# A change to a kernel

A Trainium2 kernel in Tile. Each change is traced through the code before it is run; then its result is given, and at the end why.

## The inputs

From the reference program:

~~~python
D_MODEL = 1024
BATCH = 1
SEQ = 2048
DEPTH = 1
PLE_DIM = 256
D_MIX = D_MODEL
W_GRP = D_MIX // 4
N_HEADS_GRP = 4
HEAD_DIM = W_GRP // N_HEADS_GRP
GMLP_CHUNK = 128
RGLRU_CONV = 4
RGLRU_C = 8.0
HGRN_CHUNK = 64
POOL_WINDOWS = (2, 4, 8, 16)
D_FF = 2816
FFN_CONV = 3
EPS = 1e-6
COLS_A = 2 * W_GRP
COLS_B = 2 * W_GRP
COLS_C = 4 * W_GRP
COLS_D = W_GRP
OFF_B = COLS_A
OFF_C = OFF_B + COLS_B
OFF_D = OFF_C + COLS_C
D_PROJ = OFF_D + COLS_D
kernel_name = "hymba_style_gmlp_rglru_hgrn2_pool_hybrid"
~~~

The reference program's inputs, by name, type and shape:

~~~text
x: float32 [1, 2048, 1024]
p: float32 [1, 1, 2048, 256]
norm1_g: float32 [1, 1024]
w_in: float32 [1, 1024, 2304]
a_ln_g: float32 [1, 256]
a_ln_b: float32 [1, 256]
a_ws: float32 [1, 4, 128, 128]
a_bs: float32 [1, 4, 128]
b_conv_w: float32 [1, 4, 256]
b_conv_b: float32 [1, 256]
b_wa: float32 [1, 4, 64, 64]
b_ba: float32 [1, 256]
b_wx: float32 [1, 4, 64, 64]
b_bx: float32 [1, 256]
b_lam: float32 [1, 256]
c_lb: float32 [1, 256]
c_norm_g: float32 [1, 64]
d_w: float32 [1, 4, 64, 64]
d_scale: float32 [1, 256]
w_out: float32 [1, 1024, 1024]
norm2_g: float32 [1, 1024]
w_up: float32 [1, 1024, 5632]
ffn_conv_w: float32 [1, 3, 5632]
ffn_conv_b: float32 [1, 5632]
w_down: float32 [1, 2816, 1024]
norm3_g: float32 [1, 1024]
w_pe: float32 [1, 256, 1024]
w_pg: float32 [1, 1024, 1024]
final_g: float32 [1024]
~~~

## The kernel

This version passes the check below. Parts that the changes do not touch are left out, as marked.

~~~python
import itertools
from contextlib import ExitStack
from types import SimpleNamespace
import numpy as np
import concourse.bass as bass
import concourse.tile as tile
from concourse import mybir
from concourse.masks import make_identity
from concourse._compat import with_exitstack
F32 = mybir.dt.float32
F32R = mybir.dt.float32r
BF16 = mybir.dt.bfloat16
# ... lines 13 to 16 left out
P = 128
D = 1024
KD = 8
C = 512
NT = 4
FF = 2816
NJ = FF // P
EPS = 1e-6
ZCOL = dict(f0=1280, f1=1408, q0=1024, q1=1152, xb0=512, xb1=640, d0=2048, d1=2176,
            gb0=768, gb1=896, g0=1792, g1=1920, u0=0, u1=128)
ZB = list(ZCOL)
W_Z = {n: i for i, n in enumerate(ZB)}
W_IV = 14
W_OUT = W_IV + 4
W_UP = W_OUT + 8
W_DN = W_UP + 2 * NJ
W_PG = W_DN + NJ
W_PE = W_PG + 8
W_ALL = W_PE + 2
CN = {}
_n = 0
for _name, _w in (("g1", 8), ("g2", 8), ("g3", 8), ("cw", 8), ("cb", 2), ("ba", 2), ("bx", 2), ("lam", 2),
                  ("clb", 2), ("cng", 1), ("ds", 2), ("lg", 2), ("lb", 2), ("fg", 8), ("fw", 132), ("fb", 44)):
    CN[_name] = _n
    _n += _w
NCOL = _n
NK = NJ // 2
AB11, AB12, AB22, AB21, AT2, AT1 = range(6)
DOWN = ("P1", "P6", "P7", "P5", "P3", "P4", "P2", "P2")
@with_exitstack
def trunk(ctx: ExitStack, tc: tile.TileContext, x, pT, wpk, cols, bd, wsT, bsr, masks, invd, out):
    nc = tc.nc
    V, S, G, T = nc.vector, nc.scalar, nc.gpsimd, nc.tensor
    NCH = x.shape[0]
    cst = ctx.enter_context(tc.tile_pool(name="cst", bufs=1))
    sm = ctx.enter_context(tc.tile_pool(name="sm", bufs=2))
    wp = ctx.enter_context(tc.tile_pool(name="wp", bufs=2))
    pm = ctx.enter_context(tc.tile_pool(name="pm", bufs=2, space=PSUM))
    pa = ctx.enter_context(tc.tile_pool(name="pa", bufs=4, space=PSUM))
    px = ctx.enter_context(tc.tile_pool(name="px", bufs=2, space=PSUM))
# ... lines 57 to 62 stand in the diff
    mhalf = cst.tile([P, 32], F32, tag="mhalf", name="mhalf")[:, :16]
    G.memset(mhalf, -0.5)
    ones = cst.tile([P, P], F32, tag="ones", name="ones")
    V.memset(ones, 1.0)
    onesr = cst.tile([P, P], F32R, tag="onesr", name="onesr")
    V.tensor_copy(onesr, ones)
    def cc(name, i=0, n=1):
        return col[:, CN[name] + i:CN[name] + i + n]
    ctx.enter_context(tc.manual_schedule(engines={nc.tensor.engine}))
    order = []
    for c in range(NCH):
        order += [W_Z[n] for n in ("f0", "f1", "q0", "q1")] + [W_IV + i for i in range(4)]
        order += [W_Z[n] for n in ("xb0", "xb1", "d0")]
# ... lines 76 to 81 stand in the diff
    for c in range(NCH):
        order += [W_PG + hf * 4 + kp for hf in range(2) for kp in range(4)]
    order = order[:-4]
    wq, wr, hks, NX = [], [], [], []
    wpos = [0, 0, 0]
    def w_new():
        return wp.tile([P, D], F32, tag="wr", name="wr", bufs=3)
    def w_raw(i, parts=1):
        raw = w_new()
        w = D // parts
        for n in range(parts):
            nc.sync.dma_start(raw[:, n * w:(n + 1) * w], wpk[i, :, n * w:(n + 1) * w])
        return raw
    def w_part(*src):
        raw = w_new()
        for n, (i, h) in enumerate(src):
            nc.sync.dma_start(raw[:, n * C:(n + 1) * C], wpk[i, :, h * C:(h + 1) * C])
        return raw
    def d_load(p, kk):
        r0, r1 = W_DN + 2 * kk, W_DN + 2 * kk + 1
        return dict(P1=lambda: [w_part((r0, 1))], P2=lambda: [w_part((r0, 0))], P4=lambda: [w_part((r1, 1))],
                    P5=lambda: [w_raw(r1)], P7=lambda: [w_part((r0, 1), (r1, 0))],
                    P6=lambda: [w_raw(r1), w_part((r0, 1))], P3=lambda: [w_raw(r1), w_raw(r0)])[p]()
    def d_left(p, t):
        a, a2 = t[0][:, :C], t[0][:, C:]
        if p in ("P5", "P6", "P3"):
            V.tensor_tensor(a, a, a2, op=ALU.add)
        if p == "P7":
            V.tensor_tensor(a, a, a2, op=ALU.subtract)
        if p == "P6":
            V.tensor_tensor(a, a, t[1][:, :C], op=ALU.subtract)
        if p == "P3":
            b = t[1][:, :C]
            V.tensor_tensor(b, b, t[1][:, C:], op=ALU.add)
            V.tensor_tensor(a, b, a, op=ALU.subtract)
        hi, lo = w_tile(name="wh")[:, :C], w_tile(name="wl")[:, :C]
        S.activation(hi, a, AF.Copy)
        V.tensor_tensor(lo, a, hi.bitcast(F32), op=ALU.subtract)
# ... lines 120 to 126 stand in the diff
        wpos[0] += 1
    def w_tile(dt=F32R, name="wh"):
        return wp.tile([P, D], dt, tag=name, name=name, bufs=4)
    def w_hl(raw, parts=1, eng=None):
        hi, lo = w_tile(name="wh"), w_tile(name="wl")
        w = D // parts
        for i in range(parts):
            S.activation(hi[:, i * w:(i + 1) * w], raw[:, i * w:(i + 1) * w], AF.Copy)
        for i in range(parts):
            sl = slice(i * w, (i + 1) * w)
            (eng or V).tensor_tensor(lo[:, sl], raw[:, sl], hi[:, sl].bitcast(F32), op=ALU.subtract)
        return hi, lo
    def w_up(g, v):
        H = D // 2
        a11, a12, a21, a22 = g[:, :H], g[:, H:], v[:, :H], v[:, H:]
        x1 = w_hl(g)
        sa = hks[1].tile([P, D], F32, tag="sw", name="sa", bufs=1)
        s2, s1 = sa[:, :H], sa[:, H:]
        V.tensor_tensor(s1, a21, a22, op=ALU.add)
        V.tensor_tensor(s2, s1, a11, op=ALU.subtract)
        x2 = w_hl(sa)
        V.tensor_tensor(s2, a12, s2, op=ALU.subtract)
        V.tensor_tensor(s1, a11, a21, op=ALU.subtract)
        hl = [hks[1].tile([P, H], F32R, tag=t, name=t, bufs=1) for t in ("w5h", "w5l")]
# ... lines 151 to 173 stand in the diff
    def w_ahead(eng=None):
        def ready():
            n = wpos[1]
            if n == len(order):
                return False
            u = is_up(n)
            return n < wpos[2] + (2 if u else 3) and (not u or len(hks) > 1)
        while ready():
            w_load_to(wpos[1] + 1)
            w_split(eng)
        n = wpos[1]
        w_load_to(n + (1 if is_up(n) else 2))
    def w_next(expect):
        w_ahead()
        return w_take(expect)
    def w_take(expect):
        wpos[2] += 1
        i, hi, lo = wq.pop(0)
        assert i == expect, (i, expect)
        return hi, lo
    def hkt(name):
        return hks[0].tile([P, C], F32R, tag="hk", name=name)
    def split(src, name, eng=None, mk=None):
        mk = mk or hkt
        hi = mk(name + "h")
        S.activation(hi, src, AF.Copy)
        lo = mk(name + "l")
        (eng or G).tensor_tensor(lo, src, hi.bitcast(F32), op=ALU.subtract)
        return hi, lo
    def block_k(ps, w, hT, k, terms=((1, 0), (0, 1), (0, 0))):
        ks = slice(k * P, (k + 1) * P)
        for i, (a, b) in enumerate(terms):
            T.matmul(ps, w[a][:, ks], hT[k][b], start=(k == 0 and i == 0), stop=(k == KD - 1 and i == 2))
    def block(wi, hT):
        wh, wl = w_next(wi)
        ps = pm.tile([P, C], F32, tag="mm", name="mm")
        for k in range(KD):
            block_k(ps, (wh, wl), hT, k)
        return ps
    def moving(acc, wi, act, first, last, tokens=False, ts=slice(0, C)):
        mul4(acc, w_next(wi), act, first, last, tokens, ts)
    def mul4(acc, w, act, first, last, tokens=False, ts=slice(0, C)):
        wh, wl = w
        for i in range(4):
            for k in range(2):
                ah, al = (a[:, ts] for a in act[k])
                f, l = first and k == 0, last and k == 1
                sl = slice(i * P, (i + 1) * P)
                if tokens:
                    wsl = slice(k * C, (k + 1) * C)
                    T.matmul(acc[i], al[:, sl], wh[:, wsl], start=f, stop=False)
                    T.matmul(acc[i], ah[:, sl], wl[:, wsl], start=False, stop=False)
                    T.matmul(acc[i], ah[:, sl], wh[:, wsl], start=False, stop=l)
                else:
                    wsl = slice(k * C + i * P, k * C + (i + 1) * P)
                    T.matmul(acc[i][:, ts], wl[:, wsl], ah, start=f, stop=False)
                    T.matmul(acc[i][:, ts], wh[:, wsl], al, start=False, stop=False)
                    T.matmul(acc[i][:, ts], wh[:, wsl], ah, start=False, stop=l)
    def acc4(n=NT):
        return [pa.tile([P, C], F32, tag="acc", name="acc") for _ in range(n)]
    def acc2():
        return [pm.tile([P, C], F32, tag="mm", name="mm") for _ in range(2)]
    banks = itertools.cycle((0, 0, 0, 0, 1, 1, 0, 0, 0, 0, 1, 1))
    def acc6():
        return [(pm.tile([P, C], F32, tag="mm", name="mm") if next(banks) else
                 pa.tile([P, C], F32, tag="acc", name="acc")) for _ in range(4)]
    def acc8():
        return acc2() + acc4() + [px.tile([P, C], F32, tag="mx", name="mx") for _ in range(2)]
    def n_new(nsum, rb, tmp, diag, hl=None):
        t = nsum()
        return SimpleNamespace(sum=t, sums=[t], hl=hl, hls=None, rbt=rb, tmp=tmp, diag=diag, n=0, rtag="rs", late=False)
    def n_sq(N, xb, pool=False):
        sq = N.tmp() if N.n else N.sum
        if pool:
            G.tensor_tensor(sq, xb, xb, op=ALU.mult)
# ... lines 249 to 253 left out
    def n_split(N, eng=None):
        N.hls = split(N.sum, "ns", eng, N.hl)
    def n_ss(N, whole=False, eng=None):
        nt = N.sums[0].shape[1] // P
        ps = px.tile([P, C], F32, tag="mx", name="mx")
        ms = sm.tile([P, 16], F32, tag="ms", name="ms")[:, :nt]
        if N.hls:
            for i, t in enumerate(N.hls):
                T.matmul(ps, onesr, t, start=(i == 0), stop=(i == 1))
            dg = N.tmp().rearrange("p (a b) -> p a b", a=nt)
            V.tensor_tensor(dg, ps.rearrange("p (a b) -> p a b", a=nt),
                            ident.unsqueeze(1).broadcast_to([P, nt, P]), op=ALU.mult)
            V.tensor_reduce(ms, dg, axis=mybir.AxisListType.X, op=ALU.add)
            V.tensor_scalar(ms, ms, 1.0 / D, EPS, op0=ALU.mult, op1=ALU.add)
        else:
            for i in range(nt):
                for t in N.sums:
                    T.matmul(ps[:, i:i + 1], t[:, i * P:(i + 1) * P], ones[:, 0:1], start=(t is N.sums[0]),
                             stop=(t is N.sums[-1]))
            V.tensor_scalar(ms, ps[:, :nt], 1.0 / D, EPS, op0=ALU.mult, op1=ALU.add)
        N.r = sm.tile([P, nt], F32, tag=N.rtag, name="rs", bufs=NCH if N.rtag == "rx" else 2)
        G.tensor_tensor(N.r, ms, mhalf[:, :nt], op=ALU.pow)
        if not N.late:
            n_diag(N, whole, eng)
    def n_diag(N, whole=False, eng=None, tag="r"):
# ... lines 279 to 291 left out
        V.tensor_tensor(rl, r, rh.bitcast(F32), op=ALU.subtract)
        N.d = [(onesr, diag(rh.bitcast(F32), V, F32R)), (onesr, diag(rl, eng or G, F32R))]
    def n_rb(N, psum=False):
        n = N.d[0][1].shape[1]
        ps = px.tile([P, C], F32, tag="mx", name="mx")[:, :n]
        for i, (o, d) in enumerate(N.d):
            T.matmul(ps, o, d, start=(i == 0), stop=(i == len(N.d) - 1))
        N.rb = ps
        if not psum:
            N.rb = N.rbt()[:, :n]
            S.activation(N.rb, ps, AF.Copy)
    def rb_pair(pr, rbp, nd):
        for i in range(2):
            N = NX[2 * pr + i]
            N.diag = nd
            N.rbt = lambda i=i: rbp[:, i]
            n_diag(N, False, V, "rx")
            n_rb(N)
        return rbp
    def n_gain(N, xb, gname, k):
        a = N.tmp()
        V.scalar_tensor_tensor(a, xb, cc(gname, k), N.rb, op0=ALU.mult, op1=ALU.mult)
        return a
    def n_out(N, xb, gname, k, hkt=None, eng=None):
        return split(n_gain(N, xb, gname, k), "hT", eng, hkt)
    def gained(ps, g, name):
        hi = hkt(name + "h")
        S.activation(hi, ps, AF.Identity, scale=g)
        lo = hkt(name + "l")
        V.scalar_tensor_tensor(lo, ps, g, hi.bitcast(F32), op0=ALU.mult, op1=ALU.subtract)
        return hi, lo
    with ExitStack() as st:
        hk = st.enter_context(tc.tile_pool(name="hk", bufs=28))
# ... lines 325 to 375 left out
        def n_new1(tag="qk"):
            sr = mt("s4", "nl", [P, 2, 16 + C])
            ta = mt("s2", "na", [P, 2, 16 + C])
            tb = mt(tag, "nb")
            tmp = itertools.cycle([ta[:, 0, :C], ta[:, 1, :C], tb[:, 0], tb[:, 1]])
            dg = iter([mt(f"kg{i}", "nd", [P, C], dt=F32R) for i in range(2)])
            hl = iter(())
            if tag == "qk":
                t = mt("xc", "ns", dt=F32R)
                hl = iter([t[:, 0], t[:, 1]])
            return n_new(lambda: sr[:, 0, :C], lambda: sr[:, 1, :C], lambda: next(tmp), lambda dt: next(dg),
                         lambda name: next(hl))
        def c_f(st, fb, ps=None):
# ... lines 389 to 397 left out
        def c_q(st, fb, ps=None):
# ... lines 399 to 474 left out
                ps = pa.tile([P, 2, 2, P], F32, tag="acc", name="acc")
# ... lines 476 to 482 left out
                pkv = pa.tile([P, 2, 2, P], F32, tag="acc", name="acc")
# ... lines 484 to 500 left out
                pso = pa.tile([P, 2, 2, P], F32, tag="acc", name="acc")
# ... lines 502 to 650 left out
                ps = pa.tile([P, C], F32, tag="acc", name="acc")
# ... lines 652 to 681 left out
        def d_in(st, fb):
# ... lines 683 to 696 left out
            lo, up = hs(0), hs(1)
# ... lines 698 to 714 left out
                ps = pa.tile([P, C], F32, tag="acc", name="acc")
                bdmm(ps, 4 + fb, st.ps[fb])
                st.mix[6 + fb] = gained(ps, cc("ds", fb), "mx")
        with tc.manual_schedule(engines={nc.vector.engine, nc.scalar.engine}):
# ... lines 719 to 732 left out
            psf = [pa.tile([P, C], F32, tag="acc", name="acc") for _ in range(2)]
# ... lines 734 to 762 left out
            def scaled(i, ps):
                zs[i] = half("zs")
                V.tensor_tensor(zs[i], ps, N.rb, op=ALU.mult)
# ... lines 766 to 770 left out
            psq.append(block(W_Z["q1"], u1))
# ... lines 772 to 774 left out
            h1 += [n_out(N, xs0[k], "g1", k, eng=V) for k in (2, 3)]
# ... lines 776 to 781 left out
            for h in range(4):
                G.affine_select(out=ws[:, h, :], in_=ws[:, h, :], pattern=[[1, P]], compare_op=ALU.is_ge, fill=0.0,
                                base=0, channel_multiplier=-1)
        bds = [c1.tile([P, 6 * P], F32R, tag=t, name=t) for t in ("bdh", "bdl")]
        S.activation(bds[0], bdr, AF.Copy)
        G.tensor_tensor(bds[1], bdr, bds[0].bitcast(F32), op=ALU.subtract)
        carry = SimpleNamespace(hb=halo_b, hprev=hprev, hd=halo_d)
        sidx = [0]
        for c in range(NCH):
            if c:
# ... lines 792 to 794 left out
                n_ss(NX[c - 1])
# ... lines 796 to 800 left out
            for i, blk in enumerate(blocks):
# ... lines 802 to 830 left out
            more = c + 1 < NCH
# ... lines 832 to 842 left out
            if not more:
                dg = itertools.cycle((0, 1))
                def rb0(i):
                    NX[i].diag = lambda dt: mt(f"kg{next(dg)}", "nd", [P, C], dt=dt)
                    n_diag(NX[i], False, V, "rx")
                    n_rb(NX[i], True)
                steps += [lambda: rb0(0), lambda: rb0(1)]
            if more:
                steps += [lambda: n_ss(N), lambda: n_rb(N)]
                steps += [lambda ks=ks: h1.extend([n_out(N, xs[k], "g1", k) for k in ks])
                          for ks in ((0, 1), (2, 3), (4, 5), (6,), (7,))]
            NX.append(n_new(lambda: sm.tile([P, C], F32, tag="xsum", name="xsum", bufs=1), None, lambda: half("xsq"), None))
            NX[c].rtag, NX[c].late = "rx", True
            for hf in range(2):
                acc = acc4() if hf == 0 else acc2() + acc4(2)
                for i, kp in enumerate((3, 1, 2, 0)):
                    moving(acc, W_OUT + hf * 4 + kp, st.mix[2 * kp:2 * kp + 2], kp == 3, kp == 0)
                    if steps:
                        steps.pop(0)()
                for i in range(4):
                    k = hf * 4 + i
                    xo = xp.tile([P, C], F32, tag="xo", name="xo", bufs=4)
                    nc.sync.dma_start(xo, x[c, :, k])
                    V.tensor_tensor(xo, xo, acc[i], op=ALU.add)
                    nc.sync.dma_start(x1d[c, :, k], xo)
                    n_sq(NX[c], xo)
    with ExitStack() as st:
        c2 = st.enter_context(tc.tile_pool(name="c2", bufs=1, reuse_waits="tile"))
        c3 = st.enter_context(tc.tile_pool(name="c3", bufs=1, reuse_waits="tile"))
        hks.append(c2)
        st.enter_context(tc.manual_schedule(engines={nc.sync.engine}))
        NP = NCH // 2
        hal = c3.tile([P, 2 * NJ, 2], F32, tag="hal", name="hal")
        G.memset(hal, 0.0)
        def At(name, shape=(P, 2, C), dt=F32):
            return c3.tile(list(shape), dt, tag="A", name=name, bufs=6)
        def Ht(name, shape=(P, 2, C), dt=F32):
            return c2.tile(list(shape), dt, tag="hx", name=name, bufs=28)
        def tt(name, dt=F32, tag="t", bufs=4):
            return c2.tile([P, C], dt, tag=tag, name=name, bufs=bufs)
        def gt(name, dt=F32):
            return tt(name, dt, "g", 8)
        def nd(dt):
            return tt("nd", dt)
        def n_new2():
            return n_new(lambda: gt("nsum"), lambda: gt("rb"), lambda: tt("nt"), nd, lambda name: tt(name, F32R))
        def hl2(src, mk, eng=None, name="h"):
            hi = mk(name + "h", dt=F32R)
            S.activation(hi, src, AF.Copy)
            lo = mk(name + "l", dt=F32R)
            (eng or V).tensor_tensor(lo, src, hi.bitcast(F32), op=ALU.subtract)
            return hi, lo
        def halves(hl):
            return [tuple(t[:, i] for t in hl) for i in range(2)]
        def load_p(c):
            raw = At("pr")
            nc.sync.dma_start(raw, pT[:, :, c * C:(c + 1) * C])
            hi, lo = [[gt("p", F32R) for _ in range(2)] for _ in range(2)]
            for k in range(2):
# ... lines 902 to 918 stand in the diff
        def h2_rows(pr, kb):
            rows = []
            for k in (kb, kb + 4):
                r = At("hr")
# ... lines 923 to 947 stand in the diff
            for kb in range(4):
                ks = slice(kb * P, (kb + 1) * P)
                for n, (a, b) in enumerate(((1, 0), (0, 1), (0, 0))):
                    T.matmul(ps, w[a][:, ks], h[kb][b], start=(first and kb == 0 and n == 0),
                             stop=(last and kb == 3 and n == 2), skip_group_check=True)
        def acc1():
            return pa.tile([P, C], F32, tag="acc", name="acc")
        t1s = {}
        def up_blocks(j, w, ops, pend, cg, cv, halo, lt, rt):
            a = pm.tile([P, C], F32, tag="mm", name="mm")
            prod(a, w["A11"], ops["B11"], True, False)
            halo(cg, 0, S.activation(cg[:, lt], a, AF.Copy))
            if pend:
                pend()
            b = acc1()
            prod(b, w["A12"], ops["B21"], True, True)
            V.tensor_tensor(cg[:, lt], cg[:, lt], b, op=ALU.add)
            prod(a, w["S2"], ops["T2"], False, False)
            S.activation(cg[:, rt], a, AF.Copy)
            e = acc1()
            prod(e, w["S1"], ops["T1"], True, False)
            prod(a, w["S3"], ops["T3"], False, True)
            halo(cv, 1, S.activation(cv[:, lt], a, AF.Copy))
            V.tensor_tensor(cv[:, rt], cv[:, lt], e, op=ALU.add)
            c = acc1()
# ... lines 973 to 980 stand in the diff
            cg, cv = rows
            lt, rt = slice(2, 2 + C), slice(2 + C, 2 + 2 * C)
            def halo(r, e, after):
                with tc.issue_after(after.ins):
                    S.activation(r[:, :2], hal[:, 2 * j + e], AF.Copy)
# ... lines 986 to 991 stand in the diff
                seven = ((a, "A11", "B11"), (b, "A12", "B21"), (f, "S4", "B22"), (c, "A22", "T4"), (a2, "S2", "T2"),
                         (e, "S1", "T1"), (a3, "S3", "T3"))
                for kb in range(4):
                    ks = slice(kb * P, (kb + 1) * P)
                    for ps, l, h in seven:
# ... lines 997 to 1002 stand in the diff
                V.tensor_tensor(cg[:, rt], cg[:, lt], a2, op=ALU.add)
                V.tensor_tensor(cv[:, lt], cg[:, rt], a3, op=ALU.add)
                V.tensor_tensor(cg[:, lt], cg[:, lt], b, op=ALU.add)
                V.tensor_tensor(cv[:, rt], cv[:, lt], e, op=ALU.add)
                V.tensor_tensor(cv[:, lt], cv[:, lt], c, op=ALU.add)
                V.tensor_tensor(cg[:, rt], cg[:, rt], e, op=ALU.add)
                V.tensor_tensor(cg[:, rt], cg[:, rt], f, op=ALU.add)
            else:
                a, e = up_blocks(j, w, ops, pend, cg, cv, halo, lt, rt)
            def conv(r, e):
                ch = j + e * NJ
                w0, w1, w2 = (cc("fw", t * 44 + ch) for t in range(3))
                if pr + 1 < NP:
                    G.tensor_copy(hal[:, 2 * j + e], r[:, 2 * C:])
                y = At("y", (P, 2 * C))
                S.activation(y, r[:, 2:], AF.Identity, bias=cc("fb", ch), scale=w2)
# ... lines 1019 to 1030 stand in the diff
                l, r = yg[:, :C], yg[:, C:]
                t = tt("ts")
                if j < NK:
                    V.tensor_tensor(t, r, l, op=ALU.subtract)
                    t1s[kk] = t
                    st = ((AB11, l), (AB12, r), (AT1, t))
                else:
                    V.tensor_tensor(t, r, t1s.pop(kk), op=ALU.subtract)
# ... lines 1039 to 1044 stand in the diff
            nc.sync.dma_start(t, x1d[X.c, :, 2 * i:2 * i + 2])
            X.xt.append(t)
            X.xs += [t[:, e] for e in range(2)]
        RIGHT = dict(P1=(AB11,), P2=(AB21,), P3=(AB22,), P4=(AB21, AT2), P5=(AT1,), P6=(AT2,), P7=(AB22, AB12))
        def d_right(p, kk, q=None):
            src = [At("ar") for _ in RIGHT[p]]
            for t, o in zip(src, RIGHT[p]):
                if q is None:
                    nc.sync.dma_start(t, actd[kk, :, o])
                else:
                    nc.sync.dma_start(t[:, 0], actd[kk, :, o, q])
            if q is None:
                if len(src) > 1:
                    V.tensor_tensor(src[0], src[0], src[1], op=ALU.subtract)
                return halves(hl2(src[0], Ht, V, "a"))
            t = Ht("a1", dt=F32R)
            S.activation(t[:, 0], src[0][:, 0], AF.Copy)
            V.tensor_tensor(t[:, 1], src[0][:, 0], t[:, 0].bitcast(F32), op=ALU.subtract)
            return [(t[:, 0], t[:, 1])]
        def d_prod(p, accs, qs, first, last, sides=()):
            sides = list(sides)
            for kk in range(NK):
                cur = ahead.pop(0)
                d_ahead()
                w = w_next((p, kk))
                for n, q in enumerate(qs):
                    for i in range(4):
                        for m, (a, b) in enumerate(((1, 0), (0, 1), (0, 0))):
# ... lines 1073 to 1080 left out
        def d_ahead():
            while len(ahead) < 3:
                e = next(rights, None)
                if e is None:
                    break
                ahead.append(d_right(*e))
        def add(X, k, ps):
            V.tensor_tensor(X.xs[k], X.xs[k], ps, op=ALU.add)
        def down(Xs):
# ... lines 1090 to 1092 left out
            def acc():
# ... lines 1094 to 1100 left out
            a = acc()
# ... lines 1102 to 1108 left out
            a = acc()
# ... lines 1110 to 1113 left out
            a = acc()
# ... lines 1115 to 1118 left out
            side = [lambda: None, lambda: n_ss(Xs[1].N), lambda: None, lambda: n_rb(Xs[1].N), lambda: None,
                    lambda: n_ss(Xs[3].N), lambda: None, lambda: n_rb(Xs[3].N)]
# ... lines 1121 to 1133 left out
        def h3_piece(X, kp, mk=At):
            a = At("h3")
            for e in range(2):
                V.scalar_tensor_tensor(a[:, e], X.xs[2 * kp + e], cc("g3", 2 * kp + e), X.N.rb, op0=ALU.mult, op1=ALU.mult)
            return halves(hl2(a, mk, name="h3"))
# ... lines 1139 to 1142 left out
        def load_pe(X, k):
            t = At("pl")
            for e in range(2):
                nc.sync.dma_start(t[:, e], ppd[X.c, k + e])
            return t
        pieces = iter([(c, kp) for c in (1, 3, 0, 2) for kp in range(4)])
        def h3_next():
            e = next(pieces, None)
            if e is not None:
                Xs[e[0]].h3.append(h3_piece(Xs[e[0]], e[1], Ht))
        def gates(X, mh, sides):
            pl = [load_pe(X, mh * 4), load_pe(X, mh * 4 + 2)]
            acc = acc6()
            for kp in range(4):
                moving(acc, W_PG + mh * 4 + kp, X.h3[kp], kp == 0, kp == 3)
# ... lines 1158 to 1161 left out
            for i in range(4):
                k = mh * 4 + i
                t = tt("tg")
                S.activation(t, acc[i], AF.Tanh, scale=0.5)
                gate(X.xs[k], t, pl[i // 2][:, i % 2], lambda xv: n_sq(X.NF, xv))
        outs = []
        def fin(X, N, ks, ts=slice(0, C), later=False):
            for k in ks:
                for e in range(2):
                    xv = X.xt[k][:, e, ts]
                    V.scalar_tensor_tensor(xv, xv, cc("fg", 2 * k + e), N.rb, op0=ALU.mult, op1=ALU.mult)
                outs.append((out[X.c, :, 2 * k:2 * k + 2, ts], X.xt[k][:, :, ts]))
            if not later:
                fin_out()
        def fin_out():
            while outs:
                nc.sync.dma_start(*outs.pop(0))
        js = [j + e * NK for j in range(NK) for e in range(2)]
        nothing = lambda: None
        def get_p(pr, i):
            pts[2 * pr + i] = load_p(2 * pr + i)
        pts = {}
        rows = h2_rows(0, 0)
# ... lines 1185 to 1214 stand in the diff
        down(Xs)
        P0 = None
        for c in (1, 3, 0):
            X = Xs[c]
            X.NF = n_new2()
            s0 = [nothing, nothing, nothing, lambda P0=P0: n_ss(P0.NF)] if P0 else []
            s1 = [nothing, lambda P0=P0: n_rb(P0.NF), lambda P0=P0: fin(P0, P0.NF, range(4), later=True)] if P0 else []
            if c == 1:
                s0 = [lambda: sums(2, range(4)), lambda: n_ss(Xs[0].N), lambda: sums(2, range(4, 8)), lambda: n_rb(Xs[0].N)]
                s1 = [lambda: n_split(Xs[2].N, V), nothing, lambda: n_ss(Xs[2].N), nothing]
            if c == 3:
                s0[0] = lambda: n_rb(Xs[2].N)
            if c == 0:
                s0[1] = fin_out
            gates(X, 0, s0)
            gates(X, 1, s1)
            n_split(X.NF, V)
            P0 = X
# ... lines 1233 to 1235 left out
        def w_stay(i):
            raw = w_raw(W_PG + 4 + i)
            wt.extend(halves(hl2(raw.rearrange("p (a b) -> p a b", a=2), Ht, V, "wt")))
        s0 = [lambda: w_stay(0), lambda: w_stay(1), lambda: (w_stay(2), w_stay(3), fin_out()), lambda: n_ss(P0.NF)]
# ... lines 1240 to 1247 left out
        acc = acc2() + acc4(2)
        for ti in range(2):
            ts = slice(ti * 256, ti * 256 + 256)
            sums = [NF.sum[:, ts]]
            NT_ = SimpleNamespace(sums=sums, hls=None, rbt=NF.rbt, diag=NF.diag, rtag="rs", late=False)
            def sq(xv):
                t = NF.tmp()[:, ts]
                S.activation(t, xv, AF.Square)
                if ti and i == 3:
                    sums.append(t)
                else:
                    V.tensor_tensor(sums[0], sums[0], t, op=ALU.add)
            for i in range(4):
                for k in range(KD):
                    sl = slice(i * P, (i + 1) * P)
                    for j, (a, b) in enumerate(((1, 0), (0, 1), (0, 0))):
                        T.matmul(acc[i][:, ts], wt[k][a][:, sl], h3[k][b][:, ts], start=(k == 0 and j == 0),
                                 stop=(k == KD - 1 and j == 2))
                t = tt("tg")[:, ts]
                S.activation(t, acc[i][:, ts], AF.Tanh, scale=0.5)
                gate(X.xs[4 + i][:, ts], t, pe[i][:, ts], sq)
                if ti and i == 0:
                    n_ss(N0)
                if ti and i == 1:
                    n_rb(N0)
                    fin(X, N0, range(2), slice(0, 256))
                if ti and i == 2:
                    fin(X, N0, range(2, 4), slice(0, 256))
# ... lines 1276 to 1278 left out
        n_ss(N, True)
        n_rb(N, True)
        fin(X, N, range(4), ts)
def layout(x, p, norm1_g, w_in, a_ln_g, a_ln_b, a_ws, a_bs, b_conv_w, b_conv_b, b_wa, b_ba, b_wx, b_bx, b_lam, c_lb,
           c_norm_g, d_w, d_scale, w_out, norm2_g, w_up, ffn_conv_w, ffn_conv_b, w_down, norm3_g, w_pe, w_pg, final_g):
    A = lambda t: np.asarray(t)
    x = A(x)[0]
    SEQ = x.shape[0]
    w_in, w_out, w_up, w_down, w_pe, w_pg = (A(t)[0] for t in (w_in, w_out, w_up, w_down, w_pe, w_pg))
    def blk(w, c0):
        return w.reshape(KD, P, -1)[:, :, c0:c0 + P].transpose(1, 0, 2).reshape(P, D)
    def mov(w, kp, c0):
        return w.reshape(-1, P, w.shape[1])[2 * kp:2 * kp + 2, :, c0:c0 + C].transpose(1, 0, 2).reshape(P, D)
# ... lines 1292 to 1294 left out
    t += [mov(w_out, kp, hf * C) for hf in range(2) for kp in range(4)]
    t += [blk(w_up, j * P + e * FF) for j in range(NJ) for e in range(2)]
    dn = w_down.reshape(NJ, P, 2, C)
# ... lines 1298 to 1300 left out
    t += [mov(w_pg, kp, hf * C) for hf in range(2) for kp in range(4)]
    t += [mov(w_pe, 0, hf * C) for hf in range(2)]
# ... lines 1303 to 1310 left out
    for i, w in enumerate((b_wa, b_wx, d_w)):
# ... lines 1312 to 1324 left out
    for g, w in enumerate((2, 4, 8, 16)):
# ... lines 1326 to 1328 left out
    r = dict(x=xT, pT=pT, wpk=wpk, cols=cols, bd=bd, wsT=wsT, bsr=bsr,
# ... lines 1330 to 1332 left out
def kernel(**inputs):
# ... lines 1334 to 1338 left out
    for name in _INS:
        a = lay[name]
        arrays[f"in_{name}_dram"] = a
        args.append(nc.dram_tensor(f"in_{name}_dram", a.shape, mybir.dt.from_np(a.dtype), kind="ExternalInput").ap())
# ... lines 1343 to 1348 left out
    return np.ascontiguousarray(res.transpose(0, 3, 2, 1)).reshape(1, shape[0] * C, D)
~~~

## The check

Each version is built for the chip and then run in the instruction-level simulator with its race detector on. The run must end, and the outputs must be finite and agree with the reference within bounds. A version can fail by a data race, a semaphore race, a deadlock, NaN or inf, wrong values, a read of memory that it has not written, or a refusal by the build. The simulator fills memory that was never written with NaN and refuses most reads of bytes that still belong to an earlier tile. Tile gives a tile its slot at its first write; tiles of one tag take their slots in the order in which the code first writes them, while other ready work may be reordered; a deadlock over slots is found when the kernel is built. The race detector takes semaphore waits and drains, with what follows from them, as order. Queue order serves between TensorE's matmuls and transposes, except in the row-tile case below; on another engine it does not order a compute instruction's write after an earlier compute instruction's read, whatever the distance. It also counts as data races, when nothing orders them, two engines on one PSUM bank and 32-partition quadrant, reads included; two matmuls from different row tiles of one tiling mode into one bank and quadrant; and two Pool instructions in which different Q7 cores both read or both write the same 16 partitions, the cores being counted from each operand's start partition. A wait on an engine's compute instruction covers its earlier compute instructions. Most reads of SBUF or PSUM bytes last written under another tensor's name are refused, padding included.

## Change 1, to the kernel above

~~~diff
--- before.py
+++ after.py
@@ -57,6 +57,9 @@
     x1d = tc.dram_tile([NCH, P, KD, C], F32, name="x1d")
     actd = tc.dram_tile([NK, P, 6, NCH // 2, C], F32, name="actd")
     ppd = tc.dram_tile([NCH, KD, P, C], F32, name="ppd")
+    wsd = tc.dram_tile([W_UP + 2, 2, P, D], F32, name="wsd")
+    usd = tc.dram_tile([6, P, D], F32, name="usd")
+    u5d = tc.dram_tile([2, P, D // 2], F32, name="u5d")
     col = cst.tile([P, 256], F32, tag="col", name="col")[:, :NCOL]
     ident = cst.tile([P, P], F32, tag="ident", name="ident")
     make_identity(nc, ident)
@@ -76,6 +79,9 @@
         order += [W_Z[n] for n in (("d1", "gb0") if c else ("gb0", "d1"))]
         order += [W_Z[n] for n in ("gb1", "g0", "g1", "u0", "u1")]
         order += [W_OUT + hf * 4 + kp for hf in range(2) for kp in (3, 1, 2, 0)]
+    kept = {i: i for i in range(W_UP)}
+    kept.update({W_PE + i: W_UP + i for i in range(2)})
+    kept["u", 0] = None
     for pr in range(NCH // 2):
         order += [W_PE, W_PE + 1] + [("u", j + e * NK) for j in range(NK) for e in range(2)]
     order += [(p, kk) for p in DOWN for kk in range(NK)]
@@ -120,7 +126,9 @@
         return hi, lo
     def w_load(parts=1):
         e = order[wpos[0]]
-        if isinstance(e, tuple):
+        if e in kept and e in order[:wpos[0]]:
+            wr.append(None)
+        elif isinstance(e, tuple):
             wr.append([w_raw(W_UP + 2 * e[1] + i) for i in range(2)] if e[0] == "u" else d_load(*e))
         else:
             wr.append(w_raw(e, parts))
@@ -151,23 +159,53 @@
         S.activation(hl[0], a22, AF.Copy)
         V.tensor_tensor(hl[1], a22, hl[0].bitcast(F32), op=ALU.subtract)
         x3 = w_hl(sa)
-        def part(x, i):
-            return tuple(t[:, i * H:(i + 1) * H] for t in x)
-        return dict(A11=part(x1, 0), A12=part(x1, 1), S2=part(x2, 0), S1=part(x2, 1), S4=part(x3, 0),
-                    S3=part(x3, 1), A22=tuple(hl))
+        return x1, x2, x3, hl
     def is_up(n):
         return n < len(order) and isinstance(order[n], tuple) and order[n][0] == "u"
+    def u_parts(x1, x2, x3, w5):
+        def part(x, i):
+            return tuple(t[:, i * (D // 2):(i + 1) * (D // 2)] for t in x)
+        return dict(A11=part(x1, 0), A12=part(x1, 1), S2=part(x2, 0), S1=part(x2, 1), S4=part(x3, 0),
+                    S3=part(x3, 1), A22=tuple(w5))
     def w_split(eng=None, parts=1):
         raw = wr.pop(0)
         n = wpos[1]
-        if is_up(n):
-            wq.append((order[n], w_up(*raw), None))
-        elif isinstance(order[n], tuple):
-            wq.append((order[n],) + d_left(order[n][0], raw))
+        e = order[n]
+        if raw is None:
+            if is_up(n):
+                x = [(w_tile(name="wh"), w_tile(name="wl")) for _ in range(3)]
+                w5 = [hks[1].tile([P, D // 2], F32R, tag=t, name=t, bufs=1) for t in ("w5h", "w5l")]
+                for i, t in enumerate(x[0] + x[1] + x[2]):
+                    nc.sync.dma_start(t.bitcast(F32), usd[i])
+                for i, t in enumerate(w5):
+                    nc.sync.dma_start(t.bitcast(F32), u5d[i])
+                wq.append((e, u_parts(*x, w5), None))
+            else:
+                hl = w_tile(name="wh"), w_tile(name="wl")
+                for i, t in enumerate(hl):
+                    nc.sync.dma_start(t.bitcast(F32), wsd[kept[e], i])
+                wq.append((e,) + hl)
+        elif is_up(n):
+            *x, w5 = w_up(*raw)
+            if e in kept:
+                for i, t in enumerate(x[0] + x[1] + x[2]):
+                    nc.sync.dma_start(usd[i], t.bitcast(F32))
+                for i, t in enumerate(w5):
+                    nc.sync.dma_start(u5d[i], t.bitcast(F32))
+            wq.append((e, u_parts(*x, w5), None))
+        elif isinstance(e, tuple):
+            wq.append((e,) + d_left(e[0], raw))
         else:
-            eng = eng or (V if (order[n] >= W_IV or n < 16) and n != 5 else G)
-            wq.append((order[n],) + w_hl(raw, parts, eng))
+            eng = eng or (V if (e >= W_IV or n < 16) and n != 5 else G)
+            hl = w_hl(raw, parts, eng)
+            if e in kept:
+                for i, t in enumerate(hl):
+                    nc.sync.dma_start(wsd[kept[e], i], t.bitcast(F32))
+            wq.append((e,) + hl)
         wpos[1] += 1
+    def w_one():
+        w_load_to(wpos[1] + 1)
+        w_split()
     def w_load_to(n):
         while wpos[0] < len(order) and wpos[0] < n:
             w_load()
@@ -902,17 +940,19 @@
                 S.activation(hi[k], raw[:, k], AF.Copy)
                 V.tensor_tensor(lo[k], raw[:, k], hi[k].bitcast(F32), op=ALU.subtract)
             return list(zip(hi, lo))
-        def pe_products(pr, pts, stores):
-            for hf in range(2):
-                w = w_next(W_PE + hf)
-                for e in range(2):
-                    c = 2 * pr + e
-                    acc = acc6()
-                    mul4(acc, w, pts[e], True, True)
-                    for i in range(4):
-                        t = tt("pe")
-                        S.activation(t, acc[i], AF.Copy)
-                        stores.append((ppd[c, hf * 4 + i], t))
+        def pe_products(c, hf, w, stores=None):
+            acc = acc6()
+            mul4(acc, w, pts[c], True, True)
+            def out(n):
+                for i in n:
+                    t = tt("pe")
+                    S.activation(t, acc[i], AF.Copy)
+                    st = (ppd[c, hf * 4 + i], t)
+                    if stores is None:
+                        nc.sync.dma_start(*st)
+                    else:
+                        stores.append(st)
+            return out
         def flush(stores):
             for _ in range(4):
                 nc.sync.dma_start(*stores.pop(0))
@@ -923,25 +963,27 @@
                 nc.sync.dma_start(r, x1d[2 * pr:2 * pr + 2, :, k].rearrange("c p t -> p c t"))
                 rows.append(r)
             return rows
-        def h2_kb(rows, kb, rbp, ops):
+        def h2_kb(rows, kb, rbp, ops, part=(0, 1)):
             b1, b2 = rows
-            for r, k in zip(rows, (kb, kb + 4)):
-                for o, rb in rbp:
-                    V.scalar_tensor_tensor(r[:, o], r[:, o], cc("g2", k), rb, op0=ALU.mult, op1=ALU.mult)
-            b11 = Ht("b11", dt=F32R)
-            S.activation(b11[:, 0], b1[:, 0], AF.Copy)
-            V.tensor_tensor(b11[:, 1], b1[:, 0], b11[:, 0].bitcast(F32), op=ALU.subtract)
-            ops["B11"].append((b11[:, 0], b11[:, 1]))
-            for n, o in zip(("B21", "B22"), halves(hl2(b2, Ht, V, "b2"))):
-                ops[n].append(o)
-            V.tensor_tensor(b1[:, 0], b1[:, 1], b1[:, 0], op=ALU.subtract)
-            V.tensor_tensor(b1[:, 1], b2[:, 1], b1[:, 1], op=ALU.subtract)
-            V.tensor_tensor(b2[:, 1], b2[:, 1], b1[:, 0], op=ALU.subtract)
-            V.tensor_tensor(b2[:, 0], b2[:, 0], b2[:, 1], op=ALU.subtract)
-            for n, o in zip(("T4", "T2"), halves(hl2(b2, Ht, V, "tb"))):
-                ops[n].append(o)
-            for n, o in zip(("T1", "T3"), halves(hl2(b1, Ht, V, "ta"))):
-                ops[n].append(o)
+            if 0 in part:
+                for r, k in zip(rows, (kb, kb + 4)):
+                    for o, rb in rbp:
+                        V.scalar_tensor_tensor(r[:, o], r[:, o], cc("g2", k), rb, op0=ALU.mult, op1=ALU.mult)
+                b11 = Ht("b11", dt=F32R)
+                S.activation(b11[:, 0], b1[:, 0], AF.Copy)
+                V.tensor_tensor(b11[:, 1], b1[:, 0], b11[:, 0].bitcast(F32), op=ALU.subtract)
+                ops["B11"].append((b11[:, 0], b11[:, 1]))
+                for n, o in zip(("B21", "B22"), halves(hl2(b2, Ht, V, "b2"))):
+                    ops[n].append(o)
+            if 1 in part:
+                V.tensor_tensor(b1[:, 0], b1[:, 1], b1[:, 0], op=ALU.subtract)
+                V.tensor_tensor(b1[:, 1], b2[:, 1], b1[:, 1], op=ALU.subtract)
+                V.tensor_tensor(b2[:, 1], b2[:, 1], b1[:, 0], op=ALU.subtract)
+                V.tensor_tensor(b2[:, 0], b2[:, 0], b2[:, 1], op=ALU.subtract)
+                for n, o in zip(("T4", "T2"), halves(hl2(b2, Ht, V, "tb"))):
+                    ops[n].append(o)
+                for n, o in zip(("T1", "T3"), halves(hl2(b1, Ht, V, "ta"))):
+                    ops[n].append(o)
         def new_ops():
             return {n: [] for n in ("B11", "B21", "B22", "T1", "T2", "T3", "T4")}
         def prod(ps, w, h, first, last):
@@ -973,8 +1015,8 @@
             prod(c, w["A22"], ops["T4"], True, True)
             V.tensor_tensor(cv[:, lt], cv[:, lt], c, op=ALU.add)
             return a, e
-        def up(pr, j, ops, pend, by_k=False):
-            w = w_next(("u", j))[0]
+        def up(pr, j, ops, pend, by_k=False, hook=()):
+            w = (w_take if hook else w_next)(("u", j))[0]
             rows = []
             for e in range(2):
                 rows.append(At("cr", (P, 2 + 2 * C)))
@@ -986,6 +1028,8 @@
             if by_k:
                 if pend:
                     pend()
+                if hook:
+                    hook[0]()
                 a, a2 = acc2()
                 b, e, c, f = acc4()
                 a3 = px.tile([P, C], F32, tag="mx", name="mx")
@@ -997,6 +1041,8 @@
                         for n, (i, o) in enumerate(((1, 0), (0, 1), (0, 0))):
                             T.matmul(ps, w[l][i][:, ks], ops[h][kb][o], start=(kb == 0 and n == 0),
                                      stop=(kb == 3 and n == 2), skip_group_check=True)
+                if hook:
+                    hook[1]()
                 cp = S.activation(cg[:, lt], a, AF.Copy)
                 halo(cg, 0, cp)
                 halo(cv, 1, cp)
@@ -1019,12 +1065,7 @@
                 V.scalar_tensor_tensor(y, r[:, 1:1 + 2 * C], w1, y, op0=ALU.mult, op1=ALU.add)
                 V.scalar_tensor_tensor(y, r[:, 0:2 * C], w0, y, op0=ALU.mult, op1=ALU.add)
                 return y
-            yv = conv(cv, 1)
-            def finish():
-                if not by_k:
-                    prod(e, w["S4"], ops["B22"], False, True)
-                    V.tensor_tensor(cg[:, rt], cg[:, rt], e, op=ALU.add)
-                yg = conv(cg, 0)
+            def act(yg, yv):
                 S.activation(yg, yg, AF.Gelu_apprx_tanh)
                 V.tensor_tensor(yg, yg, yv, op=ALU.mult)
                 kk = j % NK
@@ -1039,6 +1080,18 @@
                     st = ((AB21, l), (AB22, r), (AT2, t))
                 for o, v in st:
                     nc.sync.dma_start(actd[kk, :, o, pr], v)
+            if hook:
+                def conv2():
+                    yv = conv(cv, 1)
+                    yg = conv(cg, 0)
+                    return lambda: act(yg, yv)
+                return conv2
+            yv = conv(cv, 1)
+            def finish():
+                if not by_k:
+                    prod(e, w["S4"], ops["B22"], False, True)
+                    V.tensor_tensor(cg[:, rt], cg[:, rt], e, op=ALU.add)
+                act(conv(cg, 0), yv)
             return finish
         def load_x(X, i):
             t = Ht("x2")
@@ -1185,30 +1238,58 @@
         rbp = [(e, NX[e].rb) for e in range(2)]
         for i in range(2):
             get_p(0, i)
-        for pr in range(NP):
-            ops, stores = new_ops(), []
-            rows = [rows, h2_rows(pr, 1)]
-            if pr:
-                pend()
-            pend = None
-            pe_products(pr, [pts[2 * pr + i] for i in range(2)], stores)
-            for kb in range(4):
-                if kb < 2:
-                    rows.append(h2_rows(pr, kb + 2))
-                h2_kb(rows[kb], kb, rbp, ops)
-                flush(stores)
-            for n, j in enumerate(js):
-                pend = up(pr, j, ops, pend, n == 0 or (pr + 1 < NP and n == NJ - 1))
-                if pr == 0 and n == 2:
-                    n_ss(NX[NCH - 1])
-                if pr + 1 < NP:
-                    if n == 16:
-                        r = c2.tile([P, 2, C], F32, tag="rbp", name="rbp", bufs=1)
-                        rbp = [(slice(0, 2), rb_pair(pr + 1, r, nd))]
-                    if n in (18, 20):
-                        get_p(pr + 1, (n - 18) // 2)
-            if pr + 1 < NP:
-                rows = h2_rows(pr + 1, 0)
+        ops, stores, pend = new_ops(), [], None
+        rows = [rows, h2_rows(0, 1)]
+        for hf in range(2):
+            w = w_next(W_PE + hf)
+            for c in range(2):
+                pe_products(c, hf, w, stores)(range(4))
+        for kb in range(4):
+            if kb < 2:
+                rows.append(h2_rows(0, kb + 2))
+            h2_kb(rows[kb], kb, rbp, ops)
+            flush(stores)
+        for n, j in enumerate(js[:-1]):
+            pend = up(0, j, ops, pend, n == 0)
+            if n == 2:
+                n_ss(NX[NCH - 1])
+            if n == 16:
+                r = c2.tile([P, 2, C], F32, tag="rbp", name="rbp", bufs=1)
+                rbp = [(slice(0, 2), rb_pair(1, r, nd))]
+            if n in (18, 20):
+                get_p(1, (n - 18) // 2)
+        with tc.manual_schedule(engines={nc.vector.engine, nc.scalar.engine}):
+            ops2, rows = new_ops(), []
+            def before():
+                rows.append(h2_rows(1, 0))
+                w_one()
+            def after():
+                h2_kb(rows[0], 0, rbp, ops2)
+                rows.append(h2_rows(1, 1))
+            conv2 = up(0, js[-1], ops, pend, True, (before, after))
+            w_one()
+            w = w_take(W_PE)
+            pe_products(2, 0, w)(range(4))
+            ev = pe_products(3, 0, w)
+            act = conv2()
+            ev(range(2))
+            act()
+            ev(range(2, 4))
+            w_one()
+            w_load()
+            w = w_take(W_PE + 1)
+            pe_products(2, 1, w)(range(4))
+            h2_kb(rows[1], 1, rbp, ops2, (0,))
+            ev = pe_products(3, 1, w)
+            ev(range(2))
+            h2_kb(rows[1], 1, rbp, ops2, (1,))
+            ev(range(2, 4))
+            for kb in (2, 3):
+                rows.append(h2_rows(1, kb))
+                h2_kb(rows[kb], kb, rbp, ops2)
+        pend = None
+        for n, j in enumerate(js):
+            pend = up(1, j, ops2, pend, n == 0)
         d_ahead()
         pend()
         Xs = [SimpleNamespace(c=c, xt=[], xs=[], h3=[], N=n_new2()) for c in range(NCH)]
~~~

### Trace

1. The diff, in order.
 - Three DRAM tiles are added: `wsd` [28,2,128,1024], `usd` [6,128,1024] and `u5d` [2,128,512].
 - `kept` maps 0..25 and `W_PE`, `W_PE+1` (to 26, 27), plus `("u", 0)`. `w_load` appends None for a repeat of a kept entry.
 - `w_split` stores kept hi/lo tiles by sync DMA, or reloads them into fresh tiles of tags `wh`/`wl` (bufs 4) and `w5h`/`w5l` (bufs 1).
 - `w_one` forces one split, with a load first only if that entry is not loaded yet. `pe_products` now returns an evacuation closure. `h2_kb` gets `part`.
 - `up` gets `hook`, which uses `w_take` and splits finish into `conv2` and `act`.
 - The `pr` loop is unrolled. The transition runs under `manual_schedule` for VectorE and ScalarE.

2. Indices of the DRAM copies. `W_UP` = 26, so `wsd` has 28 rows and 26, 27 are the last. `W_PG`..`W_PG+7` = 92..99 and `W_PE` = 100 do not collide with `kept`. For `("u",0)`, x1, x2 and x3 give 6 tiles for `usd[0..5]`, and w5 gives 2 for `u5d`. Each is stored at its first split and read only once `e in order[:wpos[0]]`. The stores and reloads share a tensor, so Tile orders them. In bounds, and written before read.

3. Dtypes of these DMAs. The Trainium skill's DMA page says a cast needs the GpSimd path and that a float32r destination always casts. Both sides here are F32 through `t.bitcast(F32)`, so no cast arises on the sync queue.

4. First pair: does the new `usd` store block the in-order sync queue? At `w_next(W_PE + 1)`, `("u",0)` is split. The `wh` order is PE, PE1, x1, x2, x3, so x3 takes PE's slot after the hf=0 matmuls. With `banks` starting at 0, those use pa×4, then pm, pm, pa, pa. The reused pa banks are freed by ScalarE copies into the four free `t` slots. No later sync DMA is needed, so the stores go through.

5. Count the split position at the end of the first pair. Let X be the order index of js[20]; then X+1 = js[21], X+2 = W_PE, X+3 = W_PE+1, X+4 = ("u",0), X+5 = ("u",11), X+6 = ("u",1). At `w_next` for X, `wpos[2]` = X. The test `n < wpos[2] + (2 if u else 3)` splits X+1 (X+1 < X+2), then X+2 (W_PE is not up, X+2 < X+3), and stops at X+3. Now `wpos[1]` = X+3. `w_load_to(n+2)` brings `wpos[0]` to X+5 with `wr` = [None, None]. `wq` after the take is [js[21], W_PE].

6. Does W_PE's reload block sync at js[20]? With four `wh` slots it follows x3 of js[20], whose S4 half is read in js[20]'s finish, at the start of the next `up`. In between on sync come js[19]'s stores and `load_p(3)`. In tag `A`, js[20]'s `yv` takes the place of js[18]'s `yg`, whose stores were queued before the reload. S4's matmul needs neither later DMA. This one clears.

7. The hooked `up` of js[21]. `w_take` matches. `before()` queues the two row DMAs, then `w_one()` with n = X+3: PE1 reloads into the slot freed by js[21]'s x1. The matmuls of js[21] need only ops of the first pair and seven banks. `after()` then refills `hx` tiles (28 = 4 × 7), whose old readers are those matmuls, already issued. In `A`, hr3, hr4, cg, cv, yv, yg are exactly six once hr1 and hr2 are finished. No cycle here.

8. Second `w_one()`: n = X+4, `raw is None`, `is_up`. Three `wh` and three `wl` tiles are made: x1', x2' replace js[21]'s x2, x3, and x3' replaces W_PE. The x3' DMA waits for the matmuls of `pe_products(2,0)` and `(3,0)`. Could their stores, queued behind it, hold those matmuls? The `t` tag has one slot held by `t1s[10]` and three free. The second acc set needs two evacuations of the first, hence two `t` slots. The matmuls end, x3' loads, the stores go and the fourth copy proceeds. Passable.

9. `conv2`, `ev(range(2))`, `act()`, `ev(range(2, 4))` follow. The fresh `ts` tile comes after pe6 and gets a slot from an earlier completed store. `act` pops `t1s[10]`, since j = 21 gives kk = 10. Closed.

10. Third `w_one()`: n = X+5, that is ("u",11). `w_load_to(X+6)` loads two raws (`wr`, bufs 3). It is not in `kept`, so `w_split` runs `*x, w5 = w_up(*raw)`, with compute on ScalarE and VectorE, both in program order inside this block. Is there room in `wh`? The four slots hold PE1 (not yet taken), x1', x2', x3' (u0, not used before `up(1, js[0])`). `x1 = w_hl(g)` makes a fifth and `x2 = w_hl(sa)` a sixth.

11. Can PE1 be released in time for x1''? Its readers are the matmuls of `pe_products(2, 1, w)` and `(3, 1, w)`. Together they need eight accumulators against pm 2 + pa 4 = 6. So the second set waits for `S.activation(t, acc[i], AF.Copy)` of the first, and those copies stand after `S.activation(hi[...], raw[...])` of x1'' on ScalarE. x1'' waits for PE1's readers, the readers wait for ScalarE copies, and the copies wait behind x1''. A cycle.

12. Does another slot order avoid it? Even if x1'' got PE1's slot, x2'' needs one of u0's tiles. Those are read by `up(1, js[0])`, which needs `ops2["..."][1..3]`. They come from `h2_kb(rows[1]...)` and the loop `for kb in (2, 3)`, later in the same in-order VectorE and ScalarE streams. `w5h` (bufs 1) also waits on u0's A22 matmuls. Three waits close on themselves whatever the bank rotation.

13. Would the count differ if W_PE had not been split early? Then the three `w_one` calls would be PE, PE1, u0 and the bare `w_load()` would prefetch ("u",11). Step 5's test gives X+2 < X+3, so the shift does not occur.

14. Weighing. The new DRAM copies, their indices and the closures hold. The forced split of ("u",11) before PE1 and u0 are consumed asks for more `wh`/`wl` slots than four, with its releases behind it on in-order engines. It is certain on every schedule and is expected to be found over slots at the build, before any value is computed.

Verdict before the run: it deadlocks (chance of passing: 6 in 100).

### Result

The version deadlocked.

~~~text
DeadlockException: Deadlock detected!
Tile acc_9734 (needed by I-9748, InstMatmult from kernel.py::267) is waiting for a slot of tag 'acc' (without tag= or offset=, a tile's tag is its name) of pool 'pa' (bufs=4); all of that tag's slots are held by acc_9683, acc_9684, acc_9685, acc_9686.
Tile wh_9658 (needed by I-9660, InstActivation from kernel.py::142) is waiting for a slot of tag 'wh' (without tag= or offset=, a tile's tag is its name) of pool 'wp' (bufs=4); all of that tag's slots are held by wh_9411, wh_9541, wh_9543, wh_9545.
Tile wr_9681 (needed by I-9682, InstDMACopy from kernel.py::99) is waiting for a slot of tag 'wr' (without tag= or offset=, a tile's tag is its name) of pool 'wp' (bufs=3); all of that tag's slots are held by wr_9654, wr_9656, wr_9679.
If the tiles on a line above must be live at the same time, raise bufs= for their tag or give some of them another tag.
  line 1426, in kernel: with tile.TileContext(nc) as tc:
~~~

## Trying a fix

Steps 10 and 11, with step 5's count, found this: `wh_9658` is x1'' of ("u",11), `wh_9411` is PE1, and `acc_9734` waits for `acc_9683` to `acc_9686`. `w_one()` in `before()` is the surplus split. Removing that call restores the positions of the later two.

~~~diff
--- before.py
+++ after.py
@@ -1263,5 +1263,4 @@
             def before():
                 rows.append(h2_rows(1, 0))
-                w_one()
             def after():
                 h2_kb(rows[0], 0, rbp, ops2)
~~~

The two remaining calls split PE1 and ("u",0), whose tiles reuse those of js[21] and W_PE after their matmuls are issued. The bare `w_load()` then only prefetches the two raws of ("u",11), within three `wr` slots. The order of `wq` still matches every take. What remains is a fault the build had not reached: a later slot cycle, or a refusal of float32r operands that an F32 DMA reloaded. The slot count closes, so passing is likelier. Chance of passing: 77 in 100.

The patched version passed the check.

The run bears out that dropping one of the three `w_one()` calls removes the slot cycle; it does not test which call is best dropped, and the patched version was not run on a chip. The patch cures the fault for the check. It gives up queueing the reload of `W_PE + 1` ahead of the matmuls of js[21]; by step 7 that reload had to wait in any case for the matmuls that read js[21]'s x1. `W_PE` is still split early, at js[20]. Dropping the third call instead is another place, untested.

## Why change 1 failed

The rule comes from the kernel's own counts. `w_ahead` splits by `n < wpos[2] + (2 if u else 3)`, while `w_one()` splits the next entry with no such bound. Explicit splits must therefore be counted from where the lookahead stopped, and no split may need a slot whose release stands behind it on an in-order engine.

Before the change each PE weight came through `w_next`, which kept that bound, and VectorE and ScalarE were not under `manual_schedule` here.

On a chip. The build stops while the instructions are being ordered, so no program exists and nothing reaches a chip.

The trace in hindsight. The verdict before the run was right. Step 5 decided it, by finding `W_PE` already split and `wpos[1]` = X+3. Steps 10 and 11 then gave the `wh` and `acc` waits. Step 11's "eight accumulators against pm 2 + pa 4 = 6" is sharpened by the rotation: the first set holds all four `pa` banks and the second wants two of them. The trace missed the `wr` wait, where the bare `w_load()` needs a fourth raw against bufs 3. The pass of the patched version also bears out step 4, on the first pair's stores. The patched version does not take step 13's route: `W_PE` is still split early, and the two remaining calls split `W_PE + 1` and ("u", 0).

To carry over. When explicit load-and-split calls replace a lookahead helper, compute how far that helper has already run, then count the slots of each tag against the tiles whose readers sit later on an in-order engine.
